# Pooling and windowed-attention layer with Winograd feed-forward and gated embedding

A Trainium2 kernel in Tile, and a series of changes to it. Each change is traced through the code, then its result is given.

The kernel keeps float32 accuracy by splitting each operand into a high and a low part and issuing three TensorE matmuls per product, or two in attention, where one operand holds both parts side by side. It first computes the projections and pooling for 512 rows at a time and attention in 128-row blocks, applies the output projection and the first normalisation, and stores `ALPHA` times the result in `h_dram`. Both feed-forward matmuls run as seven-product schemes: `STEPS` for the first, and for the second 56 units, `SEQUENCE` times `QORDER`, whose results `gather` adds either to `acc` in SBUF or to `h_dram` by accumulating DMA. ScalarE makes the high parts, VectorE and GpSimd make the low parts and sums, and PSUM banks hold the accumulators. Tagged pools with fixed slot counts hold the tiles, and the framework's recorded dependencies between writers and readers order the engines and DMAs.

## The reference

~~~python
import math
import jax, jax.numpy as jnp
from jax import lax
import numpy as np
D_MODEL = 1024
BATCH = 1
SEQ = 1024
DEPTH = 1
PLE_DIM = 256
MIX_WIDTH = D_MODEL
POOL_WIDTH = MIX_WIDTH // 2
POOL_WINDOWS = (2, 4, 8, 16)
N_POOL_GROUPS = len(POOL_WINDOWS)
POOL_GROUP = POOL_WIDTH // N_POOL_GROUPS
HEAD_DIM = 64
ATTN_WIDTH = MIX_WIDTH - POOL_WIDTH
N_Q_HEADS = ATTN_WIDTH // HEAD_DIM
N_KV_HEADS = 2
GQA_GROUP = N_Q_HEADS // N_KV_HEADS
KV_WIDTH = N_KV_HEADS * HEAD_DIM
IN_WIDTH = POOL_WIDTH + ATTN_WIDTH + 2 * KV_WIDTH
WINDOW = 128
BLOCK = 128
D_FF = 4 * D_MODEL
LN_EPS = 1e-5
DEEPNORM_ALPHA = (2 * DEPTH) ** 0.25
DEEPNORM_BETA = (8 * DEPTH) ** -0.25
NEG_INF = -1e30
kernel_name = "hymba_pool_swa_deepnorm_layer"
def layer_norm(x, g, b):
    xf = x.astype(jnp.float32)
    mu = jnp.mean(xf, axis=-1, keepdims=True)
    xc = xf - mu
    var = jnp.mean(xc * xc, axis=-1, keepdims=True)
    y = xc * lax.rsqrt(var + LN_EPS) * g.astype(jnp.float32) + b.astype(jnp.float32)
    return y.astype(x.dtype)
def alibi_slopes(n_heads):
    h = jnp.arange(1, n_heads + 1, dtype=jnp.float32)
    return jnp.exp2(-8.0 * h / n_heads)
def pool_mixer(u, w_pool, pool_scale):
    B, S, _ = u.shape
    uf = u.astype(jnp.float32)
    cs = jnp.pad(jnp.cumsum(uf, axis=1), ((0, 0), (1, 0), (0, 0)))
    t = jnp.arange(S)
    outs = []
    for g, w in enumerate(POOL_WINDOWS):
        sl = slice(g * POOL_GROUP, (g + 1) * POOL_GROUP)
        c = cs[..., sl]
        lo = jnp.maximum(t + 1 - w, 0)
        win_sum = c[:, 1:] - c[:, lo]
        count = (t + 1 - lo).astype(jnp.float32)[None, :, None]
        outs.append(win_sum / count - uf[..., sl])
    d = jnp.stack(outs, axis=2).astype(u.dtype)
    y = jnp.einsum('bsgc,gcd->bsgd', d, w_pool).reshape(B, S, POOL_WIDTH)
    return y * pool_scale
def sliding_window_attention(q, k, v, sinks):
    B, S = q.shape[:2]
    nb = S // BLOCK
    qb = q.reshape(B, nb, BLOCK, N_KV_HEADS, GQA_GROUP, HEAD_DIM)
    def band(a):
        ab = a.reshape(B, nb, BLOCK, N_KV_HEADS, HEAD_DIM)
        prev = jnp.pad(ab, ((0, 0), (1, 0), (0, 0), (0, 0), (0, 0)))[:, :-1]
        return jnp.concatenate([prev, ab], axis=2)
    kb, vb = band(k), band(v)
    scale = 1.0 / math.sqrt(HEAD_DIM)
    scores = jnp.einsum('bnqkgd,bnjkd->bnkgqj', qb, kb).astype(jnp.float32) * scale
    qi = jnp.arange(BLOCK)
    kj = jnp.arange(2 * BLOCK)
    dist = (qi[:, None] + BLOCK - kj[None, :])
    in_band = (dist >= 0) & (dist < WINDOW)
    key_pos = jnp.arange(nb)[:, None] * BLOCK - BLOCK + kj[None, :]
    mask = in_band[None] & (key_pos >= 0)[:, None, :]
    slopes = alibi_slopes(N_Q_HEADS).reshape(N_KV_HEADS, GQA_GROUP)
    bias = -slopes[:, :, None, None] * dist.astype(jnp.float32)[None, None]
    scores = jnp.where(mask[None, :, None, None], scores + bias[None, None], NEG_INF)
    sink = sinks.astype(jnp.float32).reshape(1, 1, N_KV_HEADS, GQA_GROUP, 1, 1)
    m = jnp.maximum(jnp.max(scores, axis=-1, keepdims=True), sink)
    e = jnp.exp(scores - m)
    denom = jnp.sum(e, axis=-1, keepdims=True) + jnp.exp(sink - m)
    probs = (e / denom).astype(v.dtype)
    out = jnp.einsum('bnkgqj,bnjkd->bnqkgd', probs, vb)
    return out.reshape(B, S, ATTN_WIDTH)
def setup_inputs(seed: int = 0) -> dict:
    key = jax.random.key(seed)
    ks = jax.random.split(key, 16)
    f32 = jnp.float32
    def nrm(k, shape, std):
        return jax.random.normal(k, shape, f32) * std
    return {
        "x": nrm(ks[0], (BATCH, SEQ, D_MODEL), 1.0),
        "p": nrm(ks[1], (DEPTH, BATCH, SEQ, PLE_DIM), 1.0),
        "w_in": nrm(ks[2], (DEPTH, D_MODEL, IN_WIDTH), D_MODEL ** -0.5),
        "w_pool": nrm(ks[3], (DEPTH, N_POOL_GROUPS, POOL_GROUP, POOL_GROUP), POOL_GROUP ** -0.5),
        "pool_scale": 1.0 + nrm(ks[4], (DEPTH, POOL_WIDTH), 0.1),
        "attn_sinks": nrm(ks[5], (DEPTH, N_Q_HEADS), 0.5),
        "w_out": nrm(ks[6], (DEPTH, MIX_WIDTH, D_MODEL), MIX_WIDTH ** -0.5 * DEEPNORM_BETA),
        "ln1_g": 1.0 + nrm(ks[7], (DEPTH, D_MODEL), 0.05),
        "ln1_b": nrm(ks[8], (DEPTH, D_MODEL), 0.02),
        "w_ff1": nrm(ks[9], (DEPTH, D_MODEL, D_FF), D_MODEL ** -0.5),
        "w_ff2": nrm(ks[10], (DEPTH, D_FF, D_MODEL), D_FF ** -0.5 * DEEPNORM_BETA),
        "ln2_g": 1.0 + nrm(ks[11], (DEPTH, D_MODEL), 0.05),
        "ln2_b": nrm(ks[12], (DEPTH, D_MODEL), 0.02),
        "w_ple": nrm(ks[13], (DEPTH, PLE_DIM, D_MODEL), PLE_DIM ** -0.5),
        "w_ple_gate": nrm(ks[14], (DEPTH, D_MODEL, D_MODEL), D_MODEL ** -0.5),
        "b_ple_gate": nrm(ks[15], (DEPTH, D_MODEL), 0.02),
    }
def reference(x, p, w_in, w_pool, pool_scale, attn_sinks, w_out, ln1_g, ln1_b,
              w_ff1, w_ff2, ln2_g, ln2_b, w_ple, w_ple_gate, b_ple_gate):
    B, S, _ = x.shape
    h = x
    for i in range(DEPTH):
        z = h @ w_in[i]
        u_pool = z[..., :POOL_WIDTH]
        q = z[..., POOL_WIDTH:POOL_WIDTH + ATTN_WIDTH].reshape(B, S, N_Q_HEADS, HEAD_DIM)
        k = z[..., POOL_WIDTH + ATTN_WIDTH:POOL_WIDTH + ATTN_WIDTH + KV_WIDTH].reshape(B, S, N_KV_HEADS, HEAD_DIM)
        v = z[..., POOL_WIDTH + ATTN_WIDTH + KV_WIDTH:].reshape(B, S, N_KV_HEADS, HEAD_DIM)
        y_pool = pool_mixer(u_pool, w_pool[i], pool_scale[i])
        y_attn = sliding_window_attention(q, k, v, attn_sinks[i])
        mix = jnp.concatenate([y_pool, y_attn], axis=-1) @ w_out[i]
        h = layer_norm(DEEPNORM_ALPHA * h + mix, ln1_g[i], ln1_b[i])
        ff = jnp.square(jax.nn.relu(h @ w_ff1[i])) @ w_ff2[i]
        h = layer_norm(DEEPNORM_ALPHA * h + ff, ln2_g[i], ln2_b[i])
        gate = jax.nn.sigmoid(h @ w_ple_gate[i] + b_ple_gate[i])
        h = h + gate * (p[i] @ w_ple[i])
    return h
_drawn_inputs = setup_inputs
def setup_inputs(seed=0):
    import zlib
    import numpy as np
    out = dict(_drawn_inputs(seed))
    spreads = {}
    factors = {'attn_sinks': 8.0, 'ln1_b': 3.163, 'ln2_b': 3.22, 'b_ple_gate': 8.0}
    for name, (base, spread) in spreads.items():
        noise = np.random.default_rng([zlib.crc32(name.encode()), seed]).standard_normal(out[name].shape)
        drawn = base * np.exp(spread * noise) if base else spread * noise
        out[name] = __import__('jax').numpy.asarray(drawn.astype(out[name].dtype))
    for name, factor in factors.items():
        out[name] = (out[name] * factor).astype(out[name].dtype)
    return out
~~~

## The kernel

This version passes the check below.

~~~python
import concourse.bass as bass
import concourse.tile as tile
from concourse import mybir
from concourse.masks import make_identity
from concourse._compat import with_exitstack
from contextlib import ExitStack
F32 = mybir.dt.float32
F32R = mybir.dt.float32r
AF = mybir.ActivationFunctionType
ALU = mybir.AluOpType
P = 128
D = 1024
S = 1024
HALF = 512
NT = S // P
NK = D // P
DFF = 4096
NPAIR = DFF // P // 2
NQUAD = NPAIR // 2
NH = 8
HD = 64
LN_EPS = 1e-5
ALPHA = 2.0 ** 0.25
WINDOWS = (2, 4, 8, 16)
PAD = 16
SLOPES = [2.0 ** -(h + 1) for h in range(NH)]
FIRST = ((2, 0, 1), (0, 0, 2), (1, 0, 2), (2, 1, 2), (0, 2, 4), (2, 2, 4), (1, 2, 4), (0, 4, 8), (2, 4, 6), (1, 4, 8), (2, 6, 8))
PRODUCTS = {
    1: (((0, 0, 1), (1, 1, 1)), ((0, 0, 1), (1, 1, 1)), ((0, 0, 1), (1, 1, 1))),
    2: (((1, 0, 1), (1, 1, 1)), ((0, 0, 1),), ((1, 0, 1), (1, 1, -1))),
    3: (((0, 0, 1),), ((0, 1, 1), (1, 1, -1)), ((0, 1, 1),)),
    4: (((1, 1, 1),), ((1, 0, 1), (0, 0, -1)), ((1, 0, 1),)),
    5: (((0, 0, 1), (0, 1, 1)), ((1, 1, 1),), ((0, 0, -1), (0, 1, 1))),
    6: (((1, 0, 1), (0, 0, -1)), ((0, 0, 1), (0, 1, 1)), ((1, 1, 1),)),
    7: (((0, 1, 1), (1, 1, -1)), ((1, 0, 1), (1, 1, 1)), ((0, 0, 1),)),
}
SEQUENCE = (1, 5, 4, 3, 7, 6, 2)
MERGE = {7: 4, 6: 3}
QORDER = (6, 7, 0, 1, 2, 3, 4, 5)
NKEEP = 2
STEPS = {
    "a11": ("11", "A", False),
    "s2": ("T2", "B", False),
    "s3": ("T3", "Y", False),
    "s1": ("T1", "Z", False),
    "a12": ("21", "A", True),
    "s4": ("22", "Z", True),
    "a22": ("T4", "Y", True),
}
BLOCK = {"a11": 0, "a12": 1, "a21": 2, "a22": 3}
NPRE = 8
AHEAD = 4
@with_exitstack
def layer(ctx, tc, xT, x, pT, w_in, w_pool, pscale, sinks, w_out, ln1, w1, w2, ln2, w_ple, w_gate, bgate, bias, rcount, out):
    nc = tc.nc
    PSUM = bass.MemoryType.PSUM
    cp = ctx.enter_context(tc.tile_pool(name="cp", bufs=1))
    sb = ctx.enter_context(tc.tile_pool(name="sb", bufs=1))
    uid = [0]
    def nm(s):
        uid[0] += 1
        return f"{s}_{uid[0]}"
    def big(shape, dt=F32R):
        return sb.tile(shape, dt, tag="c", bufs=6, name=nm("c"))
    def wt(shape, dt=F32R):
        return sb.tile(shape, dt, tag="w", bufs=2, name=nm("w"))
    def nat(shape, dt=F32):
        return sb.tile(shape, dt, tag="n", bufs=8, name=nm("n"))
    def stage(shape):
        return sb.tile(shape, F32, tag="st", bufs=2, name=nm("st"))
    def small(shape):
        return sb.tile(shape, F32, tag="sm", bufs=10, name=nm("sm"))
    def high(dst, src, scale=None):
        if scale is None:
            nc.scalar.copy(out=dst, in_=src)
        else:
            nc.scalar.mul(out=dst, in_=src, mul=scale)
    def low(eng, dst, src, hi):
        eng.tensor_tensor(out=dst, in0=src, in1=hi.bitcast(F32), op=ALU.subtract)
    def load_split(dst_h, dst_l, src, shape, eng, st=None):
        st = stage(shape) if st is None else st
        nc.sync.dma_start(out=st, in_=src)
        high(dst_h, st)
        low(eng, dst_l, st, dst_h)
    def mm3(o, ah, al, bh, bl, first, last, more=False):
        nc.tensor.matmul(o, ah, bh, start=first, stop=False, skip_group_check=more)
        nc.tensor.matmul(o, ah, bl, start=False, stop=False, skip_group_check=more)
        nc.tensor.matmul(o, al, bh, start=False, stop=last, skip_group_check=more)
    def add(o, a, b, op=ALU.add):
        nc.vector.tensor_tensor(out=o, in0=a, in1=b, op=op)
    ident = cp.tile([P, P], F32, name="ident")
    make_identity(nc, ident)
    mhalf = cp.tile([P, 1], F32, name="mhalf")
    nc.vector.memset(mhalf, -0.5)
    h_dram = [tc.dram_tile([P, D], F32, name=f"hd{n}") for n in range(NT)]
    f_dram = [tc.dram_tile([P, 2, 2, 2, HALF], F32, name=f"fd{q}") for q in range(NQUAD - NKEEP)]
    pa_ctx = ExitStack()
    pa = pa_ctx.enter_context(tc.tile_pool(name="pa", bufs=1))
    ps_ctx = ExitStack()
    ps = ps_ctx.enter_context(tc.tile_pool(name="ps", bufs=1, space=PSUM))
    def keep(shape, dt=F32R):
        return pa.tile(shape, dt, tag="k", bufs=3, name=nm("k"))
    def tmp(shape, dt=F32):
        return pa.tile(shape, dt, tag="tmp", bufs=1, name=nm("tmp"))
    def row(shape, dt=F32):
        return pa.tile(shape, dt, tag="h", bufs=6, name=nm("h"))
    def acc_ps():
        return ps.tile([P, HALF], F32, tag="mm", bufs=4, name=nm("mm"))
    def tr_ps():
        return ps.tile([P, 4, P], F32, tag="pt", bufs=2, name=nm("pt"))
    xs = [[big([P, 2, 4, HALF]) for _ in range(2)] for _ in range(2)]
    def load_x(t):
        for kp in range(4):
            d = xs[t][kp // 2][:, :, (kp % 2) * 2 : (kp % 2) * 2 + 2, :]
            load_split(d[:, 0], d[:, 1], xT[t, kp], None, nc.vector, nat([P, 2, HALF]))
    def z_mm(o, w, t, k):
        xk = xs[t][k // 4]
        mm3(o, w[:, 0, k, :], w[:, 1, k, :], xk[:, 0, k % 4, :], xk[:, 1, k % 4, :], k == 0, k == NK - 1)
    def z_tile(c, t):
        w = wt([P, 2, NK, P])
        load_split(w[:, 0], w[:, 1], w_in[c], [P, NK, P], nc.vector)
        o = acc_ps()
        for k in range(NK):
            z_mm(o, w, t, k)
        return o
    def z_first():
        w = [wt([P, 2, NK, P]) for _ in range(2)]
        raw = [stage([P, NK, P]) for _ in range(2)]
        xr = [nat([P, 2, HALF]) for _ in range(4)]
        def w_part(c, a, b):
            load_split(w[c][:, 0, a:b], w[c][:, 1, a:b], w_in[c, :, a:b], None, nc.vector, raw[c][:, a:b])
        def x_part(a, b):
            d = xs[0][a // 4][:, :, a % 4 : a % 4 + b - a, :]
            load_split(d[:, 0], d[:, 1], xT[0, a // 2, :, a % 2 : a % 2 + b - a, :], None, nc.vector, xr[a // 2][:, a % 2 : a % 2 + b - a])
        for c, a, b in FIRST:
            if c < 2:
                w_part(c, a, b)
            else:
                x_part(a, b)
        os = [acc_ps() for _ in range(2)]
        for k in range(NK):
            for c in range(2):
                z_mm(os[c], w[c], 0, k)
        return os
    KH = [None] * 2
    def keys(t, o):
        KH[t] = keep([P, 2, 2, HALF])
        for g in range(2):
            r = slice(g * HD, (g + 1) * HD)
            high(KH[t][0:HD, 0, g, :], o[r, :])
            high(KH[t][HD:P, 0, g, :], o[r, :])
            low(nc.vector, KH[t][0:HD, 1, g, :], o[r, :], KH[t][0:HD, 0, g, :])
            low(nc.vector, KH[t][HD:P, 1, g, :], o[r, :], KH[t][HD:P, 0, g, :])
    VV = [None]
    def values(t, o):
        if t == 0:
            VV[0] = keep([P, NT, 2, 2, HD])
        vt = row([P, HALF])
        nc.scalar.copy(out=vt, in_=o)
        pv = tr_ps()
        for b in range(4):
            nc.tensor.transpose(pv[:, b, :], vt[:, b * P : (b + 1) * P], ident)
        v4 = pv.rearrange("p b (g d) -> p b g d", g=2)
        dst = VV[0][:, 4 * t : 4 * t + 4]
        for g in range(2):
            high(dst[:, :, g, 0, :], v4[:, :, g, :])
            low(nc.vector, dst[:, :, g, 1, :], v4[:, :, g, :], dst[:, :, g, 0, :])
    QQ = [[None] * 4 for _ in range(2)]
    def queries(t, half):
        for j in (2 * half, 2 * half + 1):
            o = z_tile(2 + j, t)
            q = nat([P, 2, HALF], F32R)
            QQ[t][j] = q
            for i in range(2):
                r = slice(i * HD, (i + 1) * HD)
                sc = HD ** -0.5 / SLOPES[2 * j + i]
                high(q[0:HD, i, :], o[r, :], sc)
                nc.vector.scalar_tensor_tensor(
                    out=q[HD:P, i, :], in0=o[r, :], scalar=sc, in1=q[0:HD, i, :].bitcast(F32),
                    op0=ALU.mult, op1=ALU.subtract,
                )
    mixA = [None] * 2
    def attention(n):
        t, c = n // 4, (n % 4) * P
        yt = pa.tile([P, 4, P], F32, tag="y", bufs=2, name=nm("y"))
        lo = 0 if n else 1
        k0 = lo * P
        for g in range(2):
            e = pa.tile([P, 4, 2 * P + 1], F32, tag="e", bufs=2, name=nm("e"))
            st = small([P, 16])
            for j in range(2):
                s = ps.tile([P, 2, 2 * P], F32, tag="s", bufs=1, name=nm("s"))
                for i in range(2):
                    ql = QQ[t][2 * g + j][:, i, c : c + P]
                    if n % 4:
                        parts = [(slice(0, 2 * P), KH[t], c - P, 2 * P)]
                    elif n:
                        parts = [(slice(0, P), KH[t - 1], HALF - P, P), (slice(P, 2 * P), KH[t], c, P)]
                    else:
                        parts = [(slice(P, 2 * P), KH[t], c, P)]
                    for dst, kt, kk, kn in parts:
                        nc.tensor.matmul(s[:, i, dst], ql, kt[:, 0, g, kk : kk + kn], start=True, stop=False)
                        nc.tensor.matmul(s[:, i, dst], ql, kt[:, 1, g, kk : kk + kn], start=False, stop=True)
                for i in range(2):
                    h = 4 * g + 2 * j + i
                    nc.vector.tensor_tensor_reduce(
                        out=e[:, 2 * j + i, k0 : 2 * P], in0=s[:, i, k0 : 2 * P], in1=nd[:, k0 : 2 * P],
                        scale=SLOPES[h], scalar=sink_sb[:, h : h + 1], op0=ALU.add, op1=ALU.max,
                        accum_out=st[:, 2 * j + i : 2 * j + i + 1],
                    )
            nc.gpsimd.tensor_copy(out=e[:, :, 2 * P], in_=sink_sb[:, 4 * g : 4 * g + 4])
            nc.vector.tensor_scalar(out=st[:, 4:8], in0=st[:, 0:4], scalar1=-1.0, scalar2=None, op0=ALU.mult)
            for i in range(4):
                nc.scalar.activation(
                    out=e[:, i, k0 : 2 * P + 1], in_=e[:, i, k0 : 2 * P + 1], func=AF.Exp,
                    bias=st[:, 4 + i : 5 + i], scale=1.0, accum_out=st[:, 8 + i : 9 + i],
                )
            nc.vector.reciprocal(out=st[:, 12:16], in_=st[:, 8:12])
            for i in range(4):
                nc.vector.tensor_scalar(
                    out=e[:, i, k0 : 2 * P], in0=e[:, i, k0 : 2 * P], scalar1=st[:, 12 + i : 13 + i], scalar2=None, op0=ALU.mult
                )
            av = ps.tile([P, HALF], F32, tag="av", bufs=1, name=nm("av"))
            for kb in range(lo, 2):
                pt = tr_ps()
                for i in range(4):
                    nc.tensor.transpose(pt[:, i, :], e[:, i, kb * P : (kb + 1) * P], ident)
                pp = pa.tile([P, 2, 4, P], F32R, tag="pp", bufs=2, name=nm("pp"))
                high(pp[:, 0], pt)
                low(nc.vector, pp[:, 1], pt, pp[:, 0])
                blk = n - 1 + kb
                nc.tensor.matmul(av, VV[0][:, blk, g], pp[:, 0], start=(kb == lo), stop=False)
                nc.tensor.matmul(av, VV[0][:, blk, g], pp[:, 1], start=False, stop=(kb == 1))
            yl = pa.tile([P, HALF], F32, tag="yl", bufs=1, name=nm("yl"))
            nc.scalar.copy(out=yl[0:HD], in_=av[HD:P, :])
            nc.vector.tensor_tensor(
                out=yt[g * HD : (g + 1) * HD].rearrange("p a b -> p (a b)"), in0=av[0:HD, :], in1=yl[0:HD], op=ALU.add
            )
        if n % 4 == 0:
            mixA[t] = big([P, 2, 4, HALF])
        m = mixA[t]
        high(m[:, 0, :, c : c + P], yt)
        low(nc.gpsimd, m[:, 1, :, c : c + P], yt, m[:, 0, :, c : c + P])
    mixP = [None] * 2
    wp = pa.tile([P, 2, 4, P], F32R, name="wp")
    halo = pa.tile([P, 4, PAD], F32, name="halo")
    nc.gpsimd.memset(halo, 0.0)
    steps = [(gi, t) for t in range(2) for gi in (3, 2, 1, 0)]
    ahead = []
    def pooling(n):
        for _ in range(n):
            while steps and len(ahead) < 2:
                gi, t = steps.pop(0)
                ahead.append((gi, t, z_tile(6 + gi, t)))
            pool_group(*ahead.pop(0))
    def pool_group(gi, t, o):
        win = WINDOWS[gi]
        u = row([P, PAD + HALF])
        nc.gpsimd.tensor_copy(out=u[:, 0:PAD], in_=halo[:, gi, :])
        nc.scalar.copy(out=u[:, PAD:], in_=o)
        if t == 0:
            nc.gpsimd.tensor_copy(out=halo[:, gi, :], in_=u[:, HALF : HALF + PAD])
        sums = [row([P, PAD + HALF]) for _ in range(2)]
        cur, a, side = 1, u, 0
        while cur < win:
            d0 = 2 * cur - 1
            b = sums[side]
            nc.gpsimd.tensor_tensor(out=b[:, d0:], in0=a[:, d0:], in1=a[:, d0 - cur : PAD + HALF - cur], op=ALU.add)
            a, side, cur = b, 1 - side, 2 * cur
        dd = sums[side][:, PAD:]
        nc.vector.scalar_tensor_tensor(
            out=dd, in0=a[:, PAD:], scalar=1.0 / win, in1=u[:, PAD:], op0=ALU.mult, op1=ALU.subtract
        )
        if t == 0:
            f = win - 1
            nc.gpsimd.tensor_tensor(out=dd[:, 0:f], in0=a[:, PAD : PAD + f], in1=rc[:, 0:f], op=ALU.mult)
            nc.gpsimd.tensor_tensor(out=dd[:, 0:f], in0=dd[:, 0:f], in1=u[:, PAD : PAD + f], op=ALU.subtract)
        dT = tmp([P, 2, HALF], F32R)
        high(dT[:, 0], dd)
        low(nc.gpsimd, dT[:, 1], dd, dT[:, 0])
        y = acc_ps()
        mm3(y, wp[:, 0, gi, :], wp[:, 1, gi, :], dT[:, 0], dT[:, 1], True, True)
        if mixP[t] is None:
            mixP[t] = big([P, 2, 4, HALF])
        m = mixP[t]
        high(m[:, 0, gi, :], y, psc[:, gi : gi + 1])
        nc.vector.scalar_tensor_tensor(
            out=m[:, 1, gi, :], in0=y, scalar=psc[:, gi : gi + 1], in1=m[:, 0, gi, :].bitcast(F32),
            op0=ALU.mult, op1=ALU.subtract,
        )
    first = z_first()
    keys(0, first[0])
    sink_sb = pa.tile([P, NH], F32, name="sink_sb")
    nc.sync.dma_start(out=sink_sb, in_=sinks.partition_broadcast(P))
    psc = pa.tile([P, 4], F32, name="psc")
    nc.sync.dma_start(out=psc, in_=pscale)
    rc = pa.tile([P, PAD], F32, name="rc")
    nc.sync.dma_start(out=rc, in_=rcount.partition_broadcast(P))
    nd = pa.tile([P, 2 * P], F32, name="nd")
    nc.sync.dma_start(out=nd, in_=bias)
    values(0, first[1])
    hn = [None] * NT
    def layer_norm(y, gb, plus):
        st = small([P, 2, 6])
        for i in range(2):
            nc.vector.bn_stats(out=st[:, i, :], in_=y[:, i * HALF : (i + 1) * HALF])
        mv = small([P, 8])
        nc.vector.bn_aggr(out=mv[:, 0:2], in_=st.rearrange("p a b -> p (a b)"))
        v, r0, e, r, m = (mv[:, i : i + 1] for i in range(2, 7))
        nc.vector.tensor_scalar(out=v, in0=mv[:, 1:2], scalar1=LN_EPS, scalar2=None, op0=ALU.add)
        nc.gpsimd.tensor_tensor(out=r0, in0=v, in1=mhalf, op=ALU.pow)
        nc.vector.scalar_tensor_tensor(out=e, in0=r0, scalar=v, in1=r0, op0=ALU.mult, op1=ALU.mult)
        nc.vector.tensor_scalar(out=e, in0=e, scalar1=-0.5, scalar2=1.5, op0=ALU.mult, op1=ALU.add)
        nc.vector.tensor_tensor(out=r, in0=r0, in1=e, op=ALU.mult)
        nc.vector.tensor_scalar(out=m, in0=mv[:, 0:1], scalar1=-1.0, scalar2=None, op0=ALU.mult)
        nc.scalar.activation(out=y, in_=y, func=AF.Identity, bias=m, scale=1.0)
        nc.vector.scalar_tensor_tensor(out=y, in0=y, scalar=r, in1=gb[0], op0=ALU.mult, op1=ALU.mult)
        for i in range(2):
            cs = slice(i * HALF, (i + 1) * HALF)
            plus[i].tensor_tensor(out=y[:, cs], in0=y[:, cs], in1=gb[1][:, cs], op=ALU.add)
    def transposed(y, j, pt):
        for k in range(4):
            kt = 4 * j + k
            nc.tensor.transpose(pt[:, k, :], y[:, kt * P : (kt + 1) * P], ident)
        return pt
    def out_load(dst, dh, kk, st):
        load_split(dst[:, 0], dst[:, 1], w_out[dh, kk], None, nc.gpsimd, st)
    def out_mm(o, n, k, w):
        m = (mixP if k < 4 else mixA)[n // 4]
        c = (n % 4) * P
        mm3(o, m[:, 0, k % 4, c : c + P], m[:, 1, k % 4, c : c + P], w[:, 0, k % 2, :], w[:, 1, k % 2, :], k == 0, k == NK - 1)
    def residual(n, dh, o):
        v = hn[n][:, dh * HALF : (dh + 1) * HALF]
        nc.vector.scalar_tensor_tensor(out=v, in0=v, scalar=ALPHA, in1=o, op0=ALU.mult, op1=ALU.add)
    def out_left(t, staging):
        blocks = range(4 * t, 4 * t + 4)
        for n in blocks:
            hn[n] = nat([P, D])
            nc.sync.dma_start(out=hn[n], in_=x[n * P : (n + 1) * P, :])
        os = [acc_ps() for _ in blocks]
        for k in range(NK):
            if k % 2 == 0:
                w = wt([P, 2, 2, HALF])
                out_load(w, 0, k // 2, staging())
            for n in blocks:
                out_mm(os[n % 4], n, k, w)
        for n in blocks:
            residual(n, 0, os[n % 4])
    wo = []
    def out_right(n):
        o = acc_ps()
        for k in range(NK):
            out_mm(o, n, k, wo[k // 4][:, k // 2 % 2])
        residual(n, 1, o)
    queries(0, 0)
    load_x(1)
    queries(0, 1)
    for n in range(4):
        attention(n)
    queries(1, 0)
    load_split(wp[:, 0], wp[:, 1], w_pool, [P, 4, P], nc.gpsimd)
    pooling(1)
    keys(1, z_tile(0, 1))
    pooling(2)
    queries(1, 1)
    values(1, z_tile(1, 1))
    attention(4)
    pooling(1)
    attention(5)
    pooling(1)
    attention(6)
    pooling(3)
    attention(7)
    pa_ctx.close()
    p1 = ctx.enter_context(tc.tile_pool(name="p1", bufs=1, reuse_waits="tile"))
    def temp(shape=(P, HALF)):
        return p1.tile(list(shape), F32, tag="t", bufs=6, name=nm("t"))
    def part(shape=(P, 2, 4, P), dt=F32R):
        return p1.tile(list(shape), dt, tag="ws", bufs=6, name=nm("ws"))
    def wide(tag, shape, dt):
        return p1.tile(shape, dt, tag=tag, bufs=1, name=nm(tag))
    X = {}
    raw = [None] * 4
    def split_to(name, c, src, eng):
        cs = slice(c * P, (c + 1) * P)
        dh = X[name][:, 0, :, cs]
        high(dh, src)
        low(eng, X[name][:, 1, :, cs], src, dh)
    def tr_av():
        return ps.tile([P, 4, P], F32, tag="av", bufs=1, name=nm("av"))
    def norm1(n):
        t, c = n // 4, n % 4
        layer_norm(hn[n], gb1, (nc.gpsimd, nc.gpsimd))
        a = transposed(hn[n], 0, tr_ps())
        b = transposed(hn[n], 1, tr_av())
        if t == 0:
            raw[c] = nat([P, 2, 4, P])
            nc.scalar.copy(out=raw[c][:, 0], in_=a)
            split_to("11", c, a, nc.vector)
            nc.scalar.copy(out=raw[c][:, 1], in_=b)
            split_to("21", c, b, nc.vector)
        else:
            r12, t1, t2 = (temp((P, 4, P)) for _ in range(3))
            nc.scalar.copy(out=r12, in_=a)
            add(t1, a, raw[c][:, 0], ALU.subtract)
            add(t2, b, t1, ALU.subtract)
            split_to("22", c, b, nc.vector)
            add(r12, b, r12, ALU.subtract)
            split_to("T1", c, t1, nc.gpsimd)
            split_to("T2", c, t2, nc.gpsimd)
            split_to("T3", c, r12, nc.vector)
            nc.gpsimd.tensor_tensor(out=t2, in0=raw[c][:, 1], in1=t2, op=ALU.subtract)
            split_to("T4", c, t2, nc.gpsimd)
        nc.scalar.mul(out=hn[n], in_=hn[n], mul=ALPHA)
        nc.gpsimd.dma_start(out=h_dram[n], in_=hn[n])
    def w_split(src):
        s = part()
        high(s[:, 0], src)
        low(nc.vector, s[:, 1], src, s[:, 0])
        return s
    def prod(o, s, name, more=False):
        xb = X[name]
        for k in range(4):
            mm3(o, s[:, 0, k, :], s[:, 1, k, :], xb[:, 0, k, :], xb[:, 1, k, :], k == 0 and not more, k == 3, more)
    def relu2(dst, src):
        nc.scalar.activation(out=dst, in_=src, func=AF.Relu)
        nc.scalar.activation(out=dst, in_=dst, func=AF.Square)
    def early(p):
        r = wt([P, 2, 4, P], F32)
        nc.sync.dma_start(out=r, in_=w1[p, :, 0:2])
        s = [w_split(r[:, i]) for i in range(2)]
        o = acc_ps()
        prod(o, s[0], "11")
        nc.scalar.copy(out=pre[:, p], in_=o)
        def rest():
            prod(o, s[1], "21", True)
            v = temp()
            relu2(v, o)
            nc.gpsimd.dma_start(out=f_dram[p // 2][:, 0, 0, p % 2], in_=v)
        return rest
    out_left(0, lambda: stage([P, 2, HALF]))
    for j in range(2):
        w = big([P, 2, 2, 2, HALF])
        for i in range(2):
            out_load(w[:, i], 1, 2 * j + i, stage([P, 2, HALF]))
        wo.append(w)
    gb1 = [stage([P, D]) for _ in range(2)]
    for j in range(2):
        nc.sync.dma_start(out=gb1[j], in_=ln1[j].partition_broadcast(P))
    for n in range(4):
        out_right(n)
    X["11"], X["21"] = (big([P, 2, 4, HALF]) for _ in range(2))
    for n in range(4):
        norm1(n)
    out_left(1, lambda: part((P, 2, HALF), F32))
    for n in range(4, NT):
        out_right(n)
    pre = wide("pre", [P, NPRE, HALF], F32)
    X["22"] = wide("x7", [P, 2, 4, HALF], F32R)
    for name in ("T1", "T2", "T3", "T4"):
        X[name] = big([P, 2, 4, HALF])
    rest = early(0)
    for p in range(1, NPRE + 1):
        if p % 2 and p // 2 < 4:
            norm1(4 + p // 2)
        after = early(p) if p < NPRE else None
        rest()
        rest = after
    ps_ctx.close()
    pf = ctx.enter_context(tc.tile_pool(name="pf", bufs=1, space=PSUM, reuse_waits="tile"))
    def bank(shape=(P, HALF)):
        return pf.tile(list(shape), F32, tag="f", bufs=8, name=nm("f"))
    raws, sums = {}, {}
    def source(p, name):
        if p not in raws:
            raws[p] = wt([P, 4, 4, P], F32)
            nc.sync.dma_start(out=raws[p], in_=w1[p])
        r = raws[p]
        if name in BLOCK:
            return r[:, BLOCK[name]]
        if name == "s2":
            sums[p] = stage([P, 2, 4, P])
            add(sums[p][:, 0], r[:, 2], r[:, 3])
            add(sums[p][:, 1], sums[p][:, 0], r[:, 0], ALU.subtract)
        elif name == "s3":
            add(r[:, 2], r[:, 0], r[:, 2], ALU.subtract)
            return r[:, 2]
        elif name == "s4":
            add(sums[p][:, 1], r[:, 1], sums[p][:, 1], ALU.subtract)
        return sums[p][:, 0 if name == "s1" else 1]
    FF = {}
    def hidden_block(p, m, n, make):
        key = (p // 2, m, n)
        if key not in FF:
            FF[key] = nat([P, 2, HALF])
        dst = FF[key][:, p % 2, :]
        make(dst)
        if p % 2 and p // 2 < NQUAD - NKEEP:
            nc.gpsimd.dma_start(out=f_dram[p // 2][:, m, n], in_=FF[key])
    B, U = {}, {}
    def square_sum(u, o):
        def make(dst):
            add(dst, u, o)
            relu2(dst, dst)
        return make
    def square_sum_v(u, o):
        def make(dst):
            add(dst, u, o)
            nc.vector.scalar_tensor_tensor(out=dst, in0=dst, scalar=0.0, in1=dst, op0=ALU.max, op1=ALU.mult)
        return make
    def finish(p, name):
        if name == "a11":
            U[p, 1] = temp()
            nc.scalar.copy(out=U[p, 1], in_=B[p, "A"])
        elif name == "s2":
            U[p, 2] = temp()
            add(U[p, 2], pre[:, p] if p < NPRE else U[p, 1], B[p, "B"])
        elif name == "s3":
            U[p, 3] = temp()
            add(U[p, 3], U[p, 2], B[p, "Y"])
        elif name == "s1":
            hidden_block(p, 1, 1, square_sum(U[p, 3], B[p, "Z"]))
        elif name == "a12":
            hidden_block(p, 0, 0, lambda dst: relu2(dst, B[p, "A"]))
        elif name == "a22":
            hidden_block(p, 1, 0, square_sum(U[p, 2], B[p, "Y"]))
        else:
            hidden_block(p, 0, 1, square_sum_v(U[p, 2], B[p, "Z"]))
    order = []
    for p in range(NPAIR - 2):
        order += [(p, name) for name in STEPS if p >= NPRE or name not in ("a11", "a12")]
    for name in STEPS:
        order += [(p, name) for p in (NPAIR - 2, NPAIR - 1)]
    ready = {}
    for i in range(len(order) + AHEAD):
        if i < len(order):
            ready[i] = w_split(source(*order[i]))
        if i < AHEAD:
            continue
        p, name = order[i - AHEAD]
        xb, where, more = STEPS[name]
        if not more:
            B[p, where] = bank()
        prod(B[p, where], ready.pop(i - AHEAD), xb, more)
        finish(p, name)
    def incoming(shape=(P, 2, HALF)):
        return part(shape, F32)
    hidden = {}
    def hid(q, t, k):
        return hidden[q][:, k, t] if q in hidden else FF[q, k, t]
    SIGN = {1: ALU.add, -1: ALU.subtract}
    units = [(i, q) for i in SEQUENCE for q in QORDER]
    blocks, operands = {}, {}
    right = wide("x7", [P, 2, 2, 2, HALF], F32R)
    def fetch(u):
        i, q = units[u]
        tb = PRODUCTS[i][1]
        first = incoming()
        nc.sync.dma_start(out=first, in_=w2[q, tb[0][0], tb[0][1]])
        blocks[u] = [first]
        if len(tb) == 2:
            src = w2[q, tb[1][0], tb[1][1]]
            if tb[1][2] == 1:
                nc.gpsimd.dma_start(out=first, in_=src, accum_op=ALU.add)
            else:
                second = incoming()
                nc.sync.dma_start(out=second, in_=src)
                blocks[u].append(second)
    def split2(s, src):
        high(s[:, 0], src)
        low(nc.vector, s[:, 1], src, s[:, 0])
        return s
    def prepare(u):
        i, q = units[u]
        ta = PRODUCTS[i][0]
        a = hid(q, *ta[0][:2])
        if len(ta) == 2:
            sa = stage([P, 2, HALF])
            eng = nc.gpsimd if i in (6, 2) else nc.vector
            eng.tensor_tensor(out=sa, in0=a, in1=hid(q, *ta[1][:2]), op=SIGN[ta[1][2]])
            a = sa
        b = blocks[u]
        if len(b) == 2:
            add(b[0], b[0], b[1], ALU.subtract)
        operands[u] = split2(wt([P, 2, 2, HALF]), a), split2(right[:, u % 2], b[0])
    def multiply(u, banks):
        i, q = units[u]
        a, b = operands.pop(u)
        first, last, more = q == QORDER[0], q == QORDER[-1], i in MERGE
        for r in range(2):
            for c in range(4):
                cs = slice(c * P, (c + 1) * P)
                mm3(banks[c], a[:, 0, r, cs], a[:, 1, r, cs], b[:, 0, r, :], b[:, 1, r, :], first and r == 0 and not more, last and r == 1, more)
    acc = []
    def gather(i, c, bk):
        copies = {}
        for t, dh, sign in PRODUCTS[i][2]:
            n, cs = 4 * t + c, slice(dh * HALF, (dh + 1) * HALF)
            if i in (7, 6, 2):
                add(acc[n][:, cs], acc[n][:, cs], bk, SIGN[sign])
                continue
            if sign not in copies:
                copies[sign] = temp()
                high(copies[sign], bk, None if sign == 1 else -1.0)
            nc.gpsimd.dma_start(out=h_dram[n][:, cs], in_=copies[sign], accum_op=ALU.add)
    gates = {}
    def gate_load(j):
        if j == 0:
            gates["b"] = nat([P, D])
            nc.sync.dma_start(out=gates["b"], in_=bgate.partition_broadcast(P))
        w = gates[j] = big([P, 2, 2, D])
        src = w_gate[2 * j * P :] if j < 4 else (w_ple, pT)[j - 4]
        for k in range(2):
            load_split(w[:, 0, k], w[:, 1, k], src[k * P : (k + 1) * P, :], None, nc.vector, incoming((P, D)))
    def gate_in(n):
        h2 = wt([P, 2, NK, P])
        for j in range(2):
            pt = transposed(acc[n], j, bank((P, 4, P)))
            dh = h2[:, 0, 4 * j : 4 * j + 4, :]
            high(dh, pt)
            low(nc.vector, h2[:, 1, 4 * j : 4 * j + 4, :], pt, dh)
        return h2
    def norm2(n):
        layer_norm(acc[n], gb2, (nc.gpsimd, nc.vector))
    for u in range(3):
        fetch(u)
    prepare(0)
    banks_of, pending = {}, []
    for u, (i, q) in enumerate(units):
        k = QORDER.index(q)
        if u < NQUAD - NKEEP:
            hidden[u] = big([P, 2, 2, 2, HALF], F32)
            nc.sync.dma_start(out=hidden[u], in_=f_dram[u])
        if u + 3 < len(units):
            fetch(u + 3)
        if u + 1 < len(units):
            prepare(u + 1)
        if k == 0:
            banks_of[i] = banks_of[MERGE[i]] if i in MERGE else [bank() for _ in range(4)]
        if i == 2 and k == 7:
            h2s = [gate_in(0)]
        multiply(u, banks_of[i])
        if i != 2 or k >= 5:
            for _ in range(2):
                if pending:
                    pending.pop(0)()
        if k == 7:
            pending += [lambda c=c, i=i: gather(i, c, banks_of[i][c]) for c in range(4)]
        if i == 7 and k == 3:
            quarter = wide("pre", [P, 4, D], F32)
            for n in range(4):
                acc.append(quarter[:, n])
                nc.sync.dma_start(out=acc[n], in_=h_dram[n])
        if i == 6:
            if k == 0:
                gb2 = [incoming((P, D)) for _ in range(2)]
                for j in range(2):
                    nc.sync.dma_start(out=gb2[j], in_=ln2[j].partition_broadcast(P))
            if k in (2, 4, 6):
                norm2(k // 2 - 1)
        if i == 2:
            if k == 0:
                norm2(3)
            if k == 2:
                for n in range(4, NT):
                    acc.append(nat([P, D]))
                    nc.sync.dma_start(out=acc[n], in_=h_dram[n])
            if k >= 2:
                gate_load(k - 2)
    for piece in pending:
        piece()
    b3, wl, pTs = gates["b"], gates[4], gates[5]
    for n in range(4, NT):
        norm2(n)
    for n in range(NT):
        if n + 1 < NT:
            h2s.append(gate_in(n + 1))
        h2 = h2s[n]
        cols = [slice(0, HALF), slice(HALF, D)] if n < NT - 1 else [slice(0, HALF), slice(HALF, HALF + HALF // 2), slice(HALF + HALF // 2, D)]
        def ple(cs):
            o = bank()[:, 0 : cs.stop - cs.start]
            for k in range(2):
                pk = pTs[:, :, k, n * P : (n + 1) * P]
                mm3(o, pk[:, 0], pk[:, 1], wl[:, 0, k, cs], wl[:, 1, k, cs], k == 0, k == 1)
            return o
        def gate(cs):
            o = bank()[:, 0 : cs.stop - cs.start]
            for k in range(NK):
                w = gates[k // 2]
                mm3(o, h2[:, 0, k, :], h2[:, 1, k, :], w[:, 0, k % 2, cs], w[:, 1, k % 2, cs], k == 0, k == NK - 1)
            return o
        def result(cs, gt, pl):
            sg = temp()[:, 0 : cs.stop - cs.start]
            nc.vector.tensor_tensor(out=sg, in0=b3[:, cs], in1=gt, op=ALU.add)
            nc.scalar.activation(out=sg, in_=sg, func=AF.Sigmoid)
            nc.vector.tensor_tensor(out=sg, in0=sg, in1=pl, op=ALU.mult)
            nc.vector.tensor_tensor(out=sg, in0=sg, in1=acc[n][:, cs], op=ALU.add)
            nc.sync.dma_start(out=out[n * P : (n + 1) * P, cs], in_=sg)
        if n == 0:
            gts = [gate(cs) for cs in cols]
            for cs, gt in zip(cols, gts):
                result(cs, gt, ple(cs))
        else:
            for cs in cols:
                pl = ple(cs)
                result(cs, gate(cs), pl)
_NAMES = ["xT", "x", "pT", "w_in", "w_pool", "pscale", "sinks", "w_out", "ln1", "w1", "w2", "ln2", "w_ple", "w_gate", "bgate", "bias", "rcount"]
def _layout(x, p, w_in, w_pool, pool_scale, attn_sinks, w_out, ln1_g, ln1_b, w_ff1, w_ff2, ln2_g, ln2_b, w_ple, w_ple_gate, b_ple_gate):
    import numpy as np
    x, p, w_in, w_pool, w_out, w_ff1, w_ff2, w_ple, w_ple_gate = (np.asarray(a) for a in (x, p, w_in, w_pool, w_out, w_ff1, w_ff2, w_ple, w_ple_gate))
    xT = x[0].T.reshape(4, 2, P, 2, HALF).transpose(3, 0, 2, 1, 4)
    win = w_in[0].reshape(NK, P, 10, P).transpose(2, 1, 0, 3)[[8, 9, 4, 5, 6, 7, 0, 1, 2, 3]]
    wpool = w_pool[0].transpose(1, 0, 2)
    psc = np.asarray(pool_scale)[0].reshape(4, P).T
    rows = np.concatenate([np.arange(512)] + [512 + h * HD + np.arange(HD) for i in range(4) for h in (i, 4 + i)])
    wo = w_out[0][rows].reshape(4, 2, P, 2, HALF).transpose(3, 0, 2, 1, 4)
    w1 = w_ff1[0].reshape(2, 4, P, NPAIR, 2, P).transpose(3, 2, 4, 0, 1, 5).reshape(NPAIR, P, 4, 4, P)
    w2 = w_ff2[0].reshape(NQUAD, 2, 2, P, 2, HALF).transpose(0, 2, 4, 3, 1, 5)
    dist = np.arange(P)[:, None] + P - np.arange(2 * P)[None, :]
    band = (dist >= 0) & (dist < P)
    bias = np.where(band, -dist, -1e33).astype(np.float32)
    rcount = (1.0 / np.arange(1, PAD + 1)).astype(np.float32)
    return {
        "xT": xT, "x": x[0], "pT": p[0, 0].T, "w_in": win, "w_pool": wpool, "pscale": psc, "sinks": np.asarray(attn_sinks)[0],
        "w_out": wo, "ln1": np.stack([np.asarray(ln1_g)[0], np.asarray(ln1_b)[0]]), "w1": w1, "w2": w2,
        "ln2": np.stack([np.asarray(ln2_g)[0], np.asarray(ln2_b)[0]]), "w_ple": w_ple[0], "w_gate": w_ple_gate[0],
        "bgate": np.asarray(b_ple_gate)[0], "bias": bias, "rcount": rcount,
    }
def kernel(**inputs):
    import numpy as np
    import concourse.bacc as bacc
    from concourse.bass_utils import run_bass_kernel_spmd
    nc = bacc.Bacc("TRN2", target_bir_lowering=False, num_devices=1, dynamic_dma_scratch_size=1024)
    arrays, args = {}, []
    laid = _layout(**inputs)
    for name in _NAMES:
        a = np.ascontiguousarray(laid[name])
        arrays[f"in_{name}"] = a
        args.append(nc.dram_tensor(f"in_{name}", a.shape, mybir.dt.from_np(a.dtype), kind="ExternalInput").ap())
    out = nc.dram_tensor("out_0", (S, D), F32, kind="ExternalOutput").ap()
    with tile.TileContext(nc, schedule_with_timeline_sim=True) as tc:
        layer(tc, *args, out)
    r = run_bass_kernel_spmd(nc, [arrays], core_ids=[0])
    return r.results[0]["out_0"].reshape(1, S, D)
~~~

## The check

Each version is built for the chip and then run in the instruction-level simulator with its race detector on. The run must end, and the outputs must be finite and agree with the reference within bounds. A version can fail by a data race (a PSUM bank conflict among them), a semaphore race, a deadlock, NaN or inf, wrong values, a read of memory that it has not written, or a refusal by the build. The simulator fills memory that was never written with NaN and refuses most reads of bytes that still belong to an earlier tile. Tile gives a tile its slot at its first write; tiles of one tag take their slots in the order in which the code first writes them, while other ready work may be reordered; a deadlock over slots is found when the kernel is built.

## Change 1, to the kernel above

~~~diff
--- before.py
+++ after.py
@@ -344,7 +344,12 @@
                 out_load(w, 0, k // 2, staging())
             for n in blocks:
                 out_mm(os[n % 4], n, k, w)
-        for n in blocks:
+        return os
+    def residual_left(t, os):
+        for n in range(4 * t, 4 * t + 4):
+            hn[n] = nat([P, D])
+            nc.sync.dma_start(out=hn[n], in_=x[n * P : (n + 1) * P, :])
+        for n in range(4 * t, 4 * t + 4):
             residual(n, 0, os[n % 4])
     wo = []
     def out_right(n):
@@ -438,7 +443,7 @@
             relu2(v, o)
             nc.gpsimd.dma_start(out=f_dram[p // 2][:, 0, 0, p % 2], in_=v)
         return rest
-    out_left(0, lambda: stage([P, 2, HALF]))
+    residual_left(0, out_left(0, lambda: stage([P, 2, HALF])))
     for j in range(2):
         w = big([P, 2, 2, 2, HALF])
         for i in range(2):
~~~

The change splits `out_left` so that it returns its accumulators, and adds `residual_left`, which loads `hn` and applies `residual`; the `t = 0` call is wrapped in it. Two things are to be checked: whether the eight `n` slots can serve every `hn` tile written by `out_left` and `residual_left`, and whether the left half of every `hn` block, for both `t`, receives its `residual`.

Tag `n` has `bufs=8`. The diff leaves `hn[n] = nat([P, D])` and its load in `out_left`, and `residual_left` repeats both. For `t = 0` the first four tiles are written by a DMA and read by nothing, because `hn[n]` is rebound before `residual`; each gives its slot back when its load is done. The second four live until `norm1` stores them to `h_dram[n]`. Four `raw` tiles bring the count to 8, and `hn[4]` to `hn[7]` take the slots that `norm1(0)` to `norm1(3)` return. The slots suffice.

`residual(n, 0, os[n % 4])` now stands only in `residual_left`, whose single call passes `t = 0`. The later line `out_left(1, lambda: part((P, 2, HALF), F32))` drops the returned list, so four accumulators are filled and never read.

Columns 0 to 511 of `hn[4]` to `hn[7]` therefore stay plain `x`, without `ALPHA` and without the mixer output. `out_right` repairs only columns 512 to 1023. `layer_norm` takes its statistics over all 1024 columns, so rows 512 to 1023 leave the layer wrong.

Verdict: it gives wrong values.

Result: the version gave wrong values.

~~~text
output 0 (1, 1024, 1024): relative error 1.516e-01 (under 2e-2 is asked for); farthest at (0, 576, 301): -1.3630963563919067 for -2.720245122909546
~~~

## Change 2, to the kernel above

~~~diff
--- before.py
+++ after.py
@@ -631,6 +631,12 @@
         if u < NQUAD - NKEEP:
             hidden[u] = big([P, 2, 2, 2, HALF], F32)
             nc.sync.dma_start(out=hidden[u], in_=f_dram[u])
+        if u == 3:
+            for j in range(2):
+                pair = wt([P, 2, D], F32)
+                for n in (2 * j, 2 * j + 1):
+                    acc.append(pair[:, n % 2])
+                    nc.sync.dma_start(out=acc[n], in_=h_dram[n])
         if u + 3 < len(units):
             fetch(u + 3)
         if u + 1 < len(units):
@@ -646,11 +652,6 @@
                     pending.pop(0)()
         if k == 7:
             pending += [lambda c=c, i=i: gather(i, c, banks_of[i][c]) for c in range(4)]
-        if i == 7 and k == 3:
-            quarter = wide("pre", [P, 4, D], F32)
-            for n in range(4):
-                acc.append(quarter[:, n])
-                nc.sync.dma_start(out=acc[n], in_=h_dram[n])
         if i == 6:
             if k == 0:
                 gb2 = [incoming((P, D)) for _ in range(2)]
~~~

The change loads `acc[0]` to `acc[3]` from `h_dram` at `u == 3`, into two `wt` pairs, instead of into `quarter` during product 7. Two things are to be checked: whether `prepare` can still obtain the `w` slots it needs while both pairs are live, and whether every `t = 0` contribution that `gather` sends to `h_dram` is contained in the values loaded into `acc`.

Tag `w` has `bufs=2`, and the new block stands before `prepare(u + 1)`. Around `u == 3` the tag's order is therefore units 2 and 3, pair 0, pair 1, unit 4. Once `multiply(2)` and `multiply(3)` have read their operands, the pairs hold both slots. Their readers include `gather` of product 7, `norm2`, `gate_in` and `result`.

Unit 4's `split2(wt([P, 2, 2, HALF]), a)` needs a slot. A pair is released only after product 7 is added to `acc`; product 7 needs units 32 to 39; their `w` tiles come behind unit 4's; unit 4 waits for a pair. The circle is closed. Behind it, `sa` of units 4 and 5 fill both `st` slots, so unit 6's waits. Unit 6 cannot overwrite `right[:, 0]` before `multiply(4)`, so the fetched blocks of units 6 to 11 fill the six `ws` slots and unit 12's fetch waits.

At the second place, products 1, 5 and 3 still send their `t = 0` results to `h_dram`, from `u = 8` on, after the load. `acc` would miss them. The deadlock is met first, when the kernel is built.

Verdict: it deadlocks.

Result: the version deadlocked.

~~~text
DeadlockException: Deadlock detected!
Tile st_727_5050 (needed by I-5051, InstTensorTensor from kernel.py::580) is waiting for a slot of tag 'st' of pool 'sb' (bufs=2); all of that tag's slots are held by st_719_4979, st_723_5015.
Tile w_720_4981 (needed by I-4982, InstTensorCopy from kernel.py::75) is waiting for a slot of tag 'w' of pool 'sb' (bufs=2); all of that tag's slots are held by w_716_4970, w_717_4973.
Tile ws_744_5192 (needed by I-5193, InstDMACopy from kernel.py::559) is waiting for a slot of tag 'ws' of pool 'p1' (bufs=6); all of that tag's slots are held by ws_718_4976, ws_722_5012, ws_726_5048, ws_729_5081, ws_732_5114, ws_735_5147.
If the tiles on a line above must be live at the same time, raise bufs= for their tag or give some of them another tag.
[cut]
~~~

## Change 3, to the kernel above

~~~diff
--- before.py
+++ after.py
@@ -70,6 +70,10 @@
         return sb.tile(shape, F32, tag="st", bufs=2, name=nm("st"))
     def small(shape):
         return sb.tile(shape, F32, tag="sm", bufs=10, name=nm("sm"))
+    nat([P, D])
+    stage([P, D])
+    wt([P, 2, NK, P])
+    small([P, 16])
     def high(dst, src, scale=None):
         if scale is None:
             nc.scalar.copy(out=dst, in_=src)
@@ -450,9 +454,9 @@
     for n in range(4):
         out_right(n)
     X["11"], X["21"] = (big([P, 2, 4, HALF]) for _ in range(2))
+    out_left(1, lambda: part((P, 2, HALF), F32))
     for n in range(4):
         norm1(n)
-    out_left(1, lambda: part((P, 2, HALF), F32))
     for n in range(4, NT):
         out_right(n)
     pre = wide("pre", [P, NPRE, HALF], F32)
@@ -531,27 +535,10 @@
         order += [(p, name) for name in STEPS if p >= NPRE or name not in ("a11", "a12")]
     for name in STEPS:
         order += [(p, name) for p in (NPAIR - 2, NPAIR - 1)]
-    ready = {}
-    for i in range(len(order) + AHEAD):
-        if i < len(order):
-            ready[i] = w_split(source(*order[i]))
-        if i < AHEAD:
-            continue
-        p, name = order[i - AHEAD]
-        xb, where, more = STEPS[name]
-        if not more:
-            B[p, where] = bank()
-        prod(B[p, where], ready.pop(i - AHEAD), xb, more)
-        finish(p, name)
     def incoming(shape=(P, 2, HALF)):
         return part(shape, F32)
-    hidden = {}
-    def hid(q, t, k):
-        return hidden[q][:, k, t] if q in hidden else FF[q, k, t]
-    SIGN = {1: ALU.add, -1: ALU.subtract}
     units = [(i, q) for i in SEQUENCE for q in QORDER]
     blocks, operands = {}, {}
-    right = wide("x7", [P, 2, 2, 2, HALF], F32R)
     def fetch(u):
         i, q = units[u]
         tb = PRODUCTS[i][1]
@@ -566,6 +553,26 @@
                 second = incoming()
                 nc.sync.dma_start(out=second, in_=src)
                 blocks[u].append(second)
+    ready = {}
+    for i in range(len(order) + AHEAD):
+        if i == len(order) - 3:
+            fetch(0)
+            fetch(1)
+        if i < len(order):
+            ready[i] = w_split(source(*order[i]))
+        if i < AHEAD:
+            continue
+        p, name = order[i - AHEAD]
+        xb, where, more = STEPS[name]
+        if not more:
+            B[p, where] = bank()
+        prod(B[p, where], ready.pop(i - AHEAD), xb, more)
+        finish(p, name)
+    hidden = {}
+    def hid(q, t, k):
+        return hidden[q][:, k, t] if q in hidden else FF[q, k, t]
+    SIGN = {1: ALU.add, -1: ALU.subtract}
+    left, right = (wide(tag, [P, 2, 2, 2, HALF], F32R) for tag in ("pre", "x7"))
     def split2(s, src):
         high(s[:, 0], src)
         low(nc.vector, s[:, 1], src, s[:, 0])
@@ -582,7 +589,7 @@
         b = blocks[u]
         if len(b) == 2:
             add(b[0], b[0], b[1], ALU.subtract)
-        operands[u] = split2(wt([P, 2, 2, HALF]), a), split2(right[:, u % 2], b[0])
+        operands[u] = split2(left[:, u % 2], a), split2(right[:, u % 2], b[0])
     def multiply(u, banks):
         i, q = units[u]
         a, b = operands.pop(u)
@@ -596,7 +603,7 @@
         copies = {}
         for t, dh, sign in PRODUCTS[i][2]:
             n, cs = 4 * t + c, slice(dh * HALF, (dh + 1) * HALF)
-            if i in (7, 6, 2):
+            if t == 0 or i in (6, 2):
                 add(acc[n][:, cs], acc[n][:, cs], bk, SIGN[sign])
                 continue
             if sign not in copies:
@@ -622,8 +629,7 @@
         return h2
     def norm2(n):
         layer_norm(acc[n], gb2, (nc.gpsimd, nc.vector))
-    for u in range(3):
-        fetch(u)
+    fetch(2)
     prepare(0)
     banks_of, pending = {}, []
     for u, (i, q) in enumerate(units):
@@ -631,6 +637,12 @@
         if u < NQUAD - NKEEP:
             hidden[u] = big([P, 2, 2, 2, HALF], F32)
             nc.sync.dma_start(out=hidden[u], in_=f_dram[u])
+        if u == 3:
+            for j in range(2):
+                pair = wt([P, 2, D], F32)
+                for n in (2 * j, 2 * j + 1):
+                    acc.append(pair[:, n % 2])
+                    nc.sync.dma_start(out=acc[n], in_=h_dram[n])
         if u + 3 < len(units):
             fetch(u + 3)
         if u + 1 < len(units):
@@ -646,11 +658,6 @@
                     pending.pop(0)()
         if k == 7:
             pending += [lambda c=c, i=i: gather(i, c, banks_of[i][c]) for c in range(4)]
-        if i == 7 and k == 3:
-            quarter = wide("pre", [P, 4, D], F32)
-            for n in range(4):
-                acc.append(quarter[:, n])
-                nc.sync.dma_start(out=acc[n], in_=h_dram[n])
         if i == 6:
             if k == 0:
                 gb2 = [incoming((P, D)) for _ in range(2)]
~~~

The change moves `out_left(1, ...)` before the first `norm1` calls, fetches two units earlier, puts left operands in the `pre` slot, and keeps `acc[0]` to `acc[3]` in two `wt` pairs. Two things are to be checked: whether `raw` can obtain `n` slots after `hn[4]` to `hn[7]` take theirs, and whether `gate_in` can obtain a `w` slot while both pairs are live.

Tag `n` has 8 slots. With `out_left(1, ...)` first, `hn[0]` to `hn[3]` and `hn[4]` to `hn[7]` fill all of them before `raw[0]` is written. The last users of `hn[0]` are the transposes, `nc.scalar.mul` and the store to `h_dram[0]`; none of them reads `raw[0]`, and the transposes go to free `pt` and `av` slots. The store frees a slot for `raw[0]`, the copies then free the PSUM tiles, and `hn[1]` to `hn[3]` follow in the same way. This place holds.

Tag `w` has 2 slots. `prepare` now uses `left`, so from `u == 3` the two pairs are the only tenants. The next `w` tile is `h2 = wt([P, 2, NK, P])` of `gate_in(0)`, called at `i == 2 and k == 7`.

Pair 0 is still read by `result` for `n` 0 and 1, pair 1 for `n` 2 and 3. `result` adds `acc[0]` to a `sg` made from `gate`, which multiplies by `h2s[0]`. So `h2s[0]` waits for a pair and pair 0 waits for `h2s[0]`. Pair 1 waits for `h2s[2]`, which stands behind `h2s[0]` in the tag's order. Neither slot is freed.

Verdict: it deadlocks.

Result: the version deadlocked.

~~~text
DeadlockException: Deadlock detected!
Tile w_877_6858 (needed by I-6864, InstTensorCopy from kernel.py::79) is waiting for a slot of tag 'w' of pool 'sb' (bufs=2); all of that tag's slots are held by w_717_4971, w_718_4974.
If the tiles on a line above must be live at the same time, raise bufs= for their tag or give some of them another tag.
  line 748, in kernel: with tile.TileContext(nc, schedule_with_timeline_sim=True) as tc:
~~~

## Change 4, to the kernel above

~~~diff
--- before.py
+++ after.py
@@ -334,9 +334,6 @@
         nc.vector.scalar_tensor_tensor(out=v, in0=v, scalar=ALPHA, in1=o, op0=ALU.mult, op1=ALU.add)
     def out_left(t, staging):
         blocks = range(4 * t, 4 * t + 4)
-        for n in blocks:
-            hn[n] = nat([P, D])
-            nc.sync.dma_start(out=hn[n], in_=x[n * P : (n + 1) * P, :])
         os = [acc_ps() for _ in blocks]
         for k in range(NK):
             if k % 2 == 0:
@@ -344,7 +341,12 @@
                 out_load(w, 0, k // 2, staging())
             for n in blocks:
                 out_mm(os[n % 4], n, k, w)
-        for n in blocks:
+        return os
+    def residual_left(t, os):
+        for n in range(4 * t, 4 * t + 4):
+            hn[n] = nat([P, D])
+            nc.sync.dma_start(out=hn[n], in_=x[n * P : (n + 1) * P, :])
+        for n in range(4 * t, 4 * t + 4):
             residual(n, 0, os[n % 4])
     wo = []
     def out_right(n):
@@ -438,7 +440,7 @@
             relu2(v, o)
             nc.gpsimd.dma_start(out=f_dram[p // 2][:, 0, 0, p % 2], in_=v)
         return rest
-    out_left(0, lambda: stage([P, 2, HALF]))
+    residual_left(0, out_left(0, lambda: stage([P, 2, HALF])))
     for j in range(2):
         w = big([P, 2, 2, 2, HALF])
         for i in range(2):
@@ -450,9 +452,10 @@
     for n in range(4):
         out_right(n)
     X["11"], X["21"] = (big([P, 2, 4, HALF]) for _ in range(2))
+    os = out_left(1, lambda: part((P, 2, HALF), F32))
     for n in range(4):
         norm1(n)
-    out_left(1, lambda: part((P, 2, HALF), F32))
+    residual_left(1, os)
     for n in range(4, NT):
         out_right(n)
     pre = wide("pre", [P, NPRE, HALF], F32)
@@ -531,27 +534,10 @@
         order += [(p, name) for name in STEPS if p >= NPRE or name not in ("a11", "a12")]
     for name in STEPS:
         order += [(p, name) for p in (NPAIR - 2, NPAIR - 1)]
-    ready = {}
-    for i in range(len(order) + AHEAD):
-        if i < len(order):
-            ready[i] = w_split(source(*order[i]))
-        if i < AHEAD:
-            continue
-        p, name = order[i - AHEAD]
-        xb, where, more = STEPS[name]
-        if not more:
-            B[p, where] = bank()
-        prod(B[p, where], ready.pop(i - AHEAD), xb, more)
-        finish(p, name)
     def incoming(shape=(P, 2, HALF)):
         return part(shape, F32)
-    hidden = {}
-    def hid(q, t, k):
-        return hidden[q][:, k, t] if q in hidden else FF[q, k, t]
-    SIGN = {1: ALU.add, -1: ALU.subtract}
     units = [(i, q) for i in SEQUENCE for q in QORDER]
     blocks, operands = {}, {}
-    right = wide("x7", [P, 2, 2, 2, HALF], F32R)
     def fetch(u):
         i, q = units[u]
         tb = PRODUCTS[i][1]
@@ -566,6 +552,26 @@
                 second = incoming()
                 nc.sync.dma_start(out=second, in_=src)
                 blocks[u].append(second)
+    ready = {}
+    for i in range(len(order) + AHEAD):
+        if i == len(order) - 3:
+            fetch(0)
+            fetch(1)
+        if i < len(order):
+            ready[i] = w_split(source(*order[i]))
+        if i < AHEAD:
+            continue
+        p, name = order[i - AHEAD]
+        xb, where, more = STEPS[name]
+        if not more:
+            B[p, where] = bank()
+        prod(B[p, where], ready.pop(i - AHEAD), xb, more)
+        finish(p, name)
+    hidden = {}
+    def hid(q, t, k):
+        return hidden[q][:, k, t] if q in hidden else FF[q, k, t]
+    SIGN = {1: ALU.add, -1: ALU.subtract}
+    left, right = (wide(tag, [P, 2, 2, 2, HALF], F32R) for tag in ("pre", "x7"))
     def split2(s, src):
         high(s[:, 0], src)
         low(nc.vector, s[:, 1], src, s[:, 0])
@@ -582,7 +588,7 @@
         b = blocks[u]
         if len(b) == 2:
             add(b[0], b[0], b[1], ALU.subtract)
-        operands[u] = split2(wt([P, 2, 2, HALF]), a), split2(right[:, u % 2], b[0])
+        operands[u] = split2(left[:, u % 2], a), split2(right[:, u % 2], b[0])
     def multiply(u, banks):
         i, q = units[u]
         a, b = operands.pop(u)
@@ -596,7 +602,7 @@
         copies = {}
         for t, dh, sign in PRODUCTS[i][2]:
             n, cs = 4 * t + c, slice(dh * HALF, (dh + 1) * HALF)
-            if i in (7, 6, 2):
+            if t == 0 or i in (6, 2):
                 add(acc[n][:, cs], acc[n][:, cs], bk, SIGN[sign])
                 continue
             if sign not in copies:
@@ -613,17 +619,16 @@
         for k in range(2):
             load_split(w[:, 0, k], w[:, 1, k], src[k * P : (k + 1) * P, :], None, nc.vector, incoming((P, D)))
     def gate_in(n):
-        h2 = wt([P, 2, NK, P])
+        h2 = [part((P, NK, P)) for _ in range(2)]
         for j in range(2):
             pt = transposed(acc[n], j, bank((P, 4, P)))
-            dh = h2[:, 0, 4 * j : 4 * j + 4, :]
+            dh = h2[0][:, 4 * j : 4 * j + 4, :]
             high(dh, pt)
-            low(nc.vector, h2[:, 1, 4 * j : 4 * j + 4, :], pt, dh)
+            low(nc.vector, h2[1][:, 4 * j : 4 * j + 4, :], pt, dh)
         return h2
     def norm2(n):
         layer_norm(acc[n], gb2, (nc.gpsimd, nc.vector))
-    for u in range(3):
-        fetch(u)
+    fetch(2)
     prepare(0)
     banks_of, pending = {}, []
     for u, (i, q) in enumerate(units):
@@ -631,6 +636,14 @@
         if u < NQUAD - NKEEP:
             hidden[u] = big([P, 2, 2, 2, HALF], F32)
             nc.sync.dma_start(out=hidden[u], in_=f_dram[u])
+        if u == 4:
+            for j in range(2):
+                pair = wt([P, 2, D], F32)
+                nc.gpsimd.tensor_copy(out=pair[:, 0, 0:1], in_=blocks[u][0][:, 0, 0:1])
+                nc.gpsimd.tensor_copy(out=pair[:, 1, 0:1], in_=blocks[u][0][:, 0, 0:1])
+                for n in (2 * j, 2 * j + 1):
+                    acc.append(pair[:, n % 2])
+                    nc.sync.dma_start(out=acc[n], in_=h_dram[n])
         if u + 3 < len(units):
             fetch(u + 3)
         if u + 1 < len(units):
@@ -646,11 +659,6 @@
                     pending.pop(0)()
         if k == 7:
             pending += [lambda c=c, i=i: gather(i, c, banks_of[i][c]) for c in range(4)]
-        if i == 7 and k == 3:
-            quarter = wide("pre", [P, 4, D], F32)
-            for n in range(4):
-                acc.append(quarter[:, n])
-                nc.sync.dma_start(out=acc[n], in_=h_dram[n])
         if i == 6:
             if k == 0:
                 gb2 = [incoming((P, D)) for _ in range(2)]
@@ -687,7 +695,7 @@
             o = bank()[:, 0 : cs.stop - cs.start]
             for k in range(NK):
                 w = gates[k // 2]
-                mm3(o, h2[:, 0, k, :], h2[:, 1, k, :], w[:, 0, k % 2, cs], w[:, 1, k % 2, cs], k == 0, k == NK - 1)
+                mm3(o, h2[0][:, k, :], h2[1][:, k, :], w[:, 0, k % 2, cs], w[:, 1, k % 2, cs], k == 0, k == NK - 1)
             return o
         def result(cs, gt, pl):
             sg = temp()[:, 0 : cs.stop - cs.start]
~~~

The change defers `hn` loads to `residual_left`, fetches two units earlier, keeps `acc[0]` to `acc[3]` in `wt` pairs from `u == 4`, and moves `gate_in` to `part` tiles. Two things are to be checked: whether those `acc` blocks collect every `t == 0` result exactly once, and whether the six `ws` slots can serve `gate_in` beside `gb2` and the `incoming` tiles.

The pairs are loaded from `h_dram[0]` to `h_dram[3]` at `u == 4`, and the first `gather` runs at `u = 8`. The one-column `tensor_copy` writes are covered by these loads, which are ordered behind them as writes to the same bytes. Each `t == 0` entry, from products 1, 5 (two), 3 and 7, takes the `add` branch, so none goes to `h_dram` too. Product 7 continues in product 4's banks, which brings product 4 in once. `left` serves `prepare`, so the two pairs keep the two `w` slots undisturbed.

Every `ws` tile is 4096 bytes per partition. `gb2` holds 2 of the 6 slots until `norm2(7)`. At `gate_in(0)` the last fetch is past; block tiles and the `gate_load` pairs are freed by their splits, whose `c` slots come from `hidden` tiles already read. `h2s[0]` and `h2s[1]` take 2 each, so 2 + 4 = 6. `gate_in(2)` uses slots returned by `gb2` or by `gate` for `n = 0`, and neither needs it.

`hn[4]` to `hn[7]` are written after `norm1(0)` to `norm1(3)`, whose stores return four `n` slots beside `raw`.

Verdict: it passes the check.

Result: the version passed the check.

## Change 5, on top of change 4

~~~diff
--- before.py
+++ after.py
@@ -70,6 +70,10 @@
         return sb.tile(shape, F32, tag="st", bufs=2, name=nm("st"))
     def small(shape):
         return sb.tile(shape, F32, tag="sm", bufs=10, name=nm("sm"))
+    nat([P, D])
+    stage([P, D])
+    wt([P, 2, NK, P])
+    small([P, 16])
     def high(dst, src, scale=None):
         if scale is None:
             nc.scalar.copy(out=dst, in_=src)
@@ -619,12 +623,12 @@
         for k in range(2):
             load_split(w[:, 0, k], w[:, 1, k], src[k * P : (k + 1) * P, :], None, nc.vector, incoming((P, D)))
     def gate_in(n):
-        h2 = [part((P, NK, P)) for _ in range(2)]
+        h2 = wt([P, 2, NK, P])
         for j in range(2):
             pt = transposed(acc[n], j, bank((P, 4, P)))
-            dh = h2[0][:, 4 * j : 4 * j + 4, :]
+            dh = h2[:, 0, 4 * j : 4 * j + 4, :]
             high(dh, pt)
-            low(nc.vector, h2[1][:, 4 * j : 4 * j + 4, :], pt, dh)
+            low(nc.vector, h2[:, 1, 4 * j : 4 * j + 4, :], pt, dh)
         return h2
     def norm2(n):
         layer_norm(acc[n], gb2, (nc.gpsimd, nc.vector))
@@ -695,7 +699,7 @@
             o = bank()[:, 0 : cs.stop - cs.start]
             for k in range(NK):
                 w = gates[k // 2]
-                mm3(o, h2[0][:, k, :], h2[1][:, k, :], w[:, 0, k % 2, cs], w[:, 1, k % 2, cs], k == 0, k == NK - 1)
+                mm3(o, h2[:, 0, k, :], h2[:, 1, k, :], w[:, 0, k % 2, cs], w[:, 1, k % 2, cs], k == 0, k == NK - 1)
             return o
         def result(cs, gt, pl):
             sg = temp()[:, 0 : cs.stop - cs.start]
~~~

The change declares four tiles near the top that nothing writes, and turns `h2` in `gate_in` from two `part` tiles into one `wt` tile. Two things are to be checked: whether the unwritten tiles leave the slots of their tags free, and whether a `w` slot is free for `h2` at `gate_in(0)` while the two pairs holding `acc[0]` to `acc[3]` still have readers.

The results of `nat([P, D])`, `stage([P, D])`, `wt([P, 2, NK, P])` and `small([P, 16])` are dropped, and no instruction writes them. A slot is given at the first write, so tags `n`, `st`, `w` and `sm` keep their 8, 2, 2 and 10 slots.

In the version it starts from, the pairs allocated at `u == 4` take both `w` slots, and nothing later asks for that tag: `prepare` writes `left`, `gate_load` uses `big`. The diff adds a third request, `h2 = wt([P, 2, NK, P])`, first written by `high(dh, pt)` of `gate_in(0)` at `i == 2 and k == 7`, unit 55.

Pair 0 carries `acc[0]` and `acc[1]`, pair 1 carries `acc[2]` and `acc[3]`. `result` reads them in its last `tensor_tensor`, on a `sg` computed from `gate`. For `n = 0`, `gate` multiplies by `h2s[0]`, so pair 0 is held until `h2s[0]` exists, and `h2s[0]` needs a slot. For `n = 2`, `gate` needs `h2s[2]`, which is behind `h2s[0]` in the same tag, so pair 1 is held too. Two slots face three live tiles, and no release can come.

Verdict: it deadlocks.

Result: the version deadlocked.

~~~text
DeadlockException: Deadlock detected!
Tile w_877_6862 (needed by I-6868, InstTensorCopy from kernel.py::79) is waiting for a slot of tag 'w' of pool 'sb' (bufs=2); all of that tag's slots are held by w_720_5006, w_721_5011.
If the tiles on a line above must be live at the same time, raise bufs= for their tag or give some of them another tag.
  line 753, in kernel: with tile.TileContext(nc, schedule_with_timeline_sim=True) as tc:
~~~
